# A change to a kernel

A Trainium2 kernel in Tile. Each change is traced through the code before it is run; then its result is given, and at the end why.

## The inputs

From the reference program:

~~~python
D_MODEL = 1024
BATCH = 1
SEQ = 512
DEPTH = 1
SSM_GROUP_CH = 16
SSM_WIDTH = D_MODEL // 2
SSM_GROUPS = SSM_WIDTH // SSM_GROUP_CH
SSM_STATE = 64
DT_MIN = 1e-3
DT_MAX = 1e-1
GMLP_WIDTH = D_MODEL // 2
GMLP_HEADS = 8
GMLP_HEAD_DIM = GMLP_WIDTH // GMLP_HEADS
CHUNK = 128
PROJ_WIDTH = SSM_WIDTH + 2 * GMLP_WIDTH + 2 * D_MODEL
N_EXPERTS = 32
TOP_K = 4
D_EXPERT = D_MODEL
SWIGLU_LIMIT = 7.0
SWIGLU_ALPHA = 1.702
ROUTE_BLOCK = 128
N_MOD = 6
EPS = 1e-6
kernel_name = 'hybrid_s5_gmlp_moe_block'
_first_inputs = setup_inputs
_narrow_inputs = setup_inputs
~~~

The reference program's inputs, by name, type and shape:

~~~text
x: float32 [1, 512, 1024]
c: float32 [1, 1024]
ada_w: float32 [1, 1024, 6144]
ada_b: float32 [1, 6144]
norm1_g: float32 [1, 1024]
w_in: float32 [1, 1024, 3584]
ssm_a_re: float32 [1, 32, 64]
ssm_a_im: float32 [1, 32, 64]
ssm_log_dt: float32 [1, 32]
ssm_b_re: float32 [1, 32, 64, 16]
ssm_b_im: float32 [1, 32, 64, 16]
ssm_c_re: float32 [1, 32, 16, 64]
ssm_c_im: float32 [1, 32, 16, 64]
ssm_d: float32 [1, 512]
ssm_glu_w: float32 [1, 512, 512]
ssm_glu_b: float32 [1, 512]
w_branch_a: float32 [1, 512, 1024]
gmlp_ln_g: float32 [1, 512]
gmlp_ln_b: float32 [1, 512]
gmlp_ws: float32 [1, 8, 128, 128]
gmlp_bs: float32 [1, 8, 128]
w_branch_b: float32 [1, 512, 1024]
w_out: float32 [1, 1024, 1024]
norm2_g: float32 [1, 1024]
router_w: float32 [1, 1024, 32]
router_b: float32 [1, 32]
moe_w_in: float32 [1, 32, 1024, 2048]
moe_b_in: float32 [1, 32, 2048]
moe_w_out: float32 [1, 32, 1024, 1024]
moe_b_out: float32 [1, 32, 1024]
final_g: float32 [1024]
~~~

## The kernel

This version passes the check below. Parts that the changes do not touch are left out, as marked.

~~~python
import math
from contextlib import ExitStack, nullcontext
import concourse.bass as bass
import concourse.tile as tile
from concourse import mybir
from concourse.bass import ds
from concourse._compat import with_exitstack
F32 = mybir.dt.float32
F32R = mybir.dt.float32r
BF16 = mybir.dt.bfloat16
I32 = mybir.dt.int32
U32 = mybir.dt.uint32
AF = mybir.ActivationFunctionType
OP = mybir.AluOpType
MAGIC = 12582912.0
TWO_PI_A = 6.28125
TWO_PI_B = 0.0019350051879882812
TWO_PI_C = 2.0 * math.pi - TWO_PI_A - TWO_PI_B
INV_TWO_PI = 1.0 / (2.0 * math.pi)
LN2_A = 0.693359375
LN2_B = math.log(2.0) - LN2_A
EPS = 1e-6
RSQRT_MAGIC = 1597463007.0
S, D = 512, 1024
NE, TOPK, DE = 32, 4, 1024
SLOT = 32
NBMAX = S // SLOT
LIMIT, ALPHA = 7.0, 1.702
def dap(src, offset, dims):
    return bass.AP(tensor=src.tensor, offset=src.offset + offset, ap=dims)
@with_exitstack
def tile_hybrid_block(ctx: ExitStack, tc: tile.TileContext, x, c, ada_w, ada_b, norm1_g, w_in,
# ... lines 33 to 38 left out
    PS = bass.MemoryType.PSUM
    const = ctx.enter_context(tc.tile_pool(name="const", bufs=1))
    big = ctx.enter_context(tc.tile_pool(name="big", bufs=nh))
    dram = ctx.enter_context(tc.tile_pool(name="dram", bufs=1, space=bass.MemoryType.DRAM))
    front = ExitStack()
    sm = front.enter_context(tc.tile_pool(name="sm", bufs=1))
    sst = ExitStack()
    ssm = sst.enter_context(tc.tile_pool(name="ssm", bufs=1, side="right"))
    wst = ExitStack()
    wsp = wst.enter_context(tc.tile_pool(name="wsp", bufs=3))
    psg = front.enter_context(tc.tile_pool(name="psg", bufs=4, space=PS))
    psm = front.enter_context(tc.tile_pool(name="psm", bufs=4, space=PS))
    def H(shape, dt=F32, name="h"):
        return big.tile(shape, dt, tag="H", name=name)
    def G():
        return psg.tile([128, 512], F32, tag="g", name="g")
    def M():
        return psm.tile([128, 512], F32, tag="m", name="m")
    def dump(name, ap):
        if dbg is not None and name in dbg:
            gp.dma_start(dbg[name], ap)
    jp = sm.tile([128, 128], I32, name="jp")
    gp.iota(jp, pattern=[[1, 128]], base=0, channel_multiplier=-1)
    ident = const.tile([128, 128], F32, name="ident")
    v.tensor_scalar(ident, jp, 0.0, None, op0=OP.is_equal)
    halfpi = const.tile([128, 1], F32, name="halfpi")
    v.memset(halfpi, math.pi / 2)
    iota_c = sm.tile([128, 128], F32, name="iota_c")
    gp.iota(iota_c, pattern=[[1, 128]], base=0, channel_multiplier=0,
            allow_small_or_imprecise_dtypes=True)
    ET = mybir.EngineType
# ... lines 70 to 72 left out
    rt, sml = ssm.tile([128, 128], F32, name="rt"), ssm.tile([128, 34], F32, name="sml")
    rows, cR = sm.tile([64, 128], F32, name="rows"), sm.tile([8, 128], F32, name="cR")
# ... lines 75 to 85 left out
    def quarter_rows(src, offset):
        t = wsp.tile([128, 256], F32, tag="rb", bufs=3, name="rb")
        gp.dma_start(t, dap(src, offset, [[256, 4], [0, 32], [1, 256]]))
        return t
    def ada_load(vec):
        t = []
        for kk in range(4):
            w = H([128, 2, 1024], name="adaw")
            sy.dma_start(w, dap(ada_w, 2 * kk * 128 * 6144 + vec * 1024,
                                [[6144, 128], [128 * 6144, 2], [1, 1024]]))
            t.append(w)
        return t
    def wload(src, width, k0, col, n=4):
        w = H([128, 4, 512], name="wraw")
        for k in range(0, 4, n):
            sy.dma_start(w[:, k:k + n],
                         dap(src, (k0 + k) * 128 * width + col, [[width, 128], [128 * width, n], [1, 512]]))
        return w
    def wloads(src, width, K, col):
        return [wload(src, width, k0, col) for k0 in range(0, K, 4)]
# ... lines 106 to 131 left out
    def rsqrt_steps(dst, ms, pool, n):
        t = pool.tile([128, n], F32, tag="rs_t", bufs=2, name="rs_t")
        u = pool.tile([128, n], F32, tag="rs_u", bufs=2, name="rs_u")
        yield v.tensor_scalar(t, ms, EPS, None, op0=OP.add)
        yield v.tensor_scalar(dst.bitcast(I32), t.bitcast(I32), -0.5, RSQRT_MAGIC, op0=OP.mult, op1=OP.add)
        for _ in range(3):
            yield v.tensor_mul(u, dst, dst)
            yield v.tensor_mul(u, u, t)
            yield v.tensor_scalar(u, u, -0.5, 1.5, op0=OP.mult, op1=OP.add)
            yield v.tensor_mul(dst, dst, u)
    def rsqrt_of(dst, ms, pool, n):
        for _ in rsqrt_steps(dst, ms, pool, n):
            pass
    def split(dst_hi, dst_lo, src, lo=v):
        sc.activation(dst_hi, src, AF.Copy)
        lo.tensor_sub(dst_lo, src, dst_hi)
    later = []
    class Later:
        def __init__(self, engine):
            self.engine = engine
        def __getattr__(self, op):
            return lambda *a, **k: later.append(lambda: getattr(self.engine, op)(*a, **k))
    lv, ls = Later(v), Later(sc)
    def later_run(n):
        for f in later[:n]:
            f()
        del later[:n]
    def tt(shape, name):
        return ssm.tile([128] + list(shape), F32, name=name)
# ... lines 161 to 166 left out
    cT = sm.tile([128, 8], F32, name="cT")
    sc.activation(cT, cps[:, 0:8], AF.Silu)
    vecs = sm.tile([128, 36], F32, name="vecs")
    b0_c, b1_c, g1_c = vecs[:, 0:8], vecs[:, 8:16], vecs[:, 16:24]
    glu_bc, bs_c = vecs[:, 24:28], vecs[:, 28:36]
    are, aim = cols[:, 0:16], cols[:, 16:32]
# ... lines 173 to 187 left out
    ki = ssm.tile([128, 16], I32, name="ki")
# ... lines 189 to 194 left out
    def reduce_angle(dst, src, kt):
        lv.tensor_scalar(kt, src, INV_TWO_PI, MAGIC, op0=OP.mult, op1=OP.add)
        lv.tensor_scalar(kt, kt, MAGIC, None, op0=OP.subtract)
        lv.scalar_tensor_tensor(dst, kt, -TWO_PI_A, src, op0=OP.mult, op1=OP.add)
        lv.scalar_tensor_tensor(dst, kt, -TWO_PI_B, dst, op0=OP.mult, op1=OP.add)
        lv.scalar_tensor_tensor(dst, kt, -TWO_PI_C, dst, op0=OP.mult, op1=OP.add)
        lv.tensor_scalar(dst, dst, -math.pi, math.pi, op0=OP.max, op1=OP.min)
# ... lines 202 to 218 left out
    LB = tt([2, 4, 16], "LB")
    LC = tt([2, 4, 16], "LC")
# ... lines 221 to 224 left out
    def cmul(dr, di, ar, ai, br, bi, p, q):
        lv.tensor_mul(p, ar, br)
        lv.tensor_mul(q, ai, bi)
        lv.tensor_sub(dr, p, q)
        lv.tensor_mul(p, ar, bi)
        lv.tensor_mul(q, ai, br)
        lv.tensor_add(di, p, q)
# ... lines 232 to 254 left out
    CB = tt([2, 4, 16], "CB")
# ... lines 256 to 269 left out
    ssq8, ssq = sm.tile([128, 2, 4], F32, name="ssq8"), sm.tile([128, 4], F32, name="ssq")
# ... lines 271 to 275 left out
    cTr = sm.tile([128, 8, 32], F32, name="cTr")
    ones32 = sm.tile([128, 32], F32, name="ones32")
# ... lines 278 to 281 left out
    rstd1 = sm.tile([128, 4], F32, name="rstd1")
# ... lines 283 to 291 left out
    between = []
    def between_run(n):
        for f in between[:n]:
            f()
        del between[:n]
    def ada_products(vec, w):
        ada_rows[vec] = w, quarter_rows(ada_b, 1024 * vec), quarter_rows(norm2_g, 0) if vec == 4 else None
        a = w[0][:, 0]
        between.append(lambda: v.tensor_scalar(a, a, cT[:, 0:1], None, op0=OP.mult))
        for k in range(1, 8):
            between.append(lambda k=k: v.scalar_tensor_tensor(a, w[k // 2][:, k % 2], cT[:, k:k + 1], a,
                                                              op0=OP.mult, op1=OP.add))
    def ada_sum(w):
        ps = M()
        for q in range(4):
            pe.matmul(ps[32 * q:32 * q + 32, 0:256], ones32, w[0][:, 0, 256 * q:256 * q + 256], start=True, stop=True)
        return ps
    def to_cols(row, name):
        ps = M()
        for j in range(2):
            pe.transpose(ps[:, 128 * j:128 * j + 128], row[:, 128 * j:128 * j + 128], ident)
        col = const.tile([128, 8], F32, name=name)
        v.tensor_copy(col.rearrange("p (q j) -> p q j", j=2),
                      ps[:, 0:256].rearrange("p (j q r) -> p q j r", j=2, q=4)[:, :, :, 0])
        return col
    splits, split_done = [], [0]
    def product(acts, channel_major, evac, raws, lo=gp):
        P = dict(acts=acts, cm=channel_major, evac=evac, ws={}, base=len(splits), n=len(acts) // 2)
        for kp in range(P["n"]):
            splits.append((P, kp, raws[kp // 2][:, 2 * (kp % 2):2 * (kp % 2) + 2, :], lo))
        return P
    def split_to(n):
        for P, kp, raw, lo in splits[split_done[0]:n]:
            whi = wsp.tile([128, 2, 512], F32R, tag="whi", name="whi")
            wlo = wsp.tile([128, 2, 512], F32R, tag="wlo", name="wlo")
            split(whi, wlo, raw, lo)
            P["ws"][kp] = (whi, wlo)
        split_done[0] = max(split_done[0], min(n, len(splits)))
# ... lines 330 to 344 left out
    def step(P, kp, ahead=2, bank=G):
        if kp == 0:
            P["ps"] = [bank() for _ in range(4)]
        split_to(P["base"] + kp + 1 + ahead)
        for m in range(4):
            block(P, kp, m)
    def steps(P, ahead=2, bank=G):
        for kp in range(P["n"]):
            step(P, kp, ahead, bank)
    def expand(dre, dim, coef, xre, xim, tmp, k0, neg):
        def cc(i):
            return coef[:, i, :, k0:k0 + 4].rearrange("p t k -> p k t").unsqueeze(3).to_broadcast([128, 4, 4, 16])
        def xx(a_):
            return a_[:, k0:k0 + 4].unsqueeze(2).to_broadcast([128, 4, 4, 16])
        re, im, p, q = [tmp[:, n].rearrange("p (k t h) -> p k t h", k=4, t=4) for n in range(4)]
# ... lines 360 to 372 left out
    def operators_b(qd):
        expand(Be[qd][0], Be[qd][1], CB, bre, bim, ex[qd][:, 1], 4 * qd, False)
    def transposed_b(qd):
        for a_ in range(2):
            ps = M()
            for j in range(4):
                pe.transpose(ps[:, 128 * j:128 * j + 128], Be[qd][a_][:, j], ident)
            sc.activation(BT[a_][:, 4 * qd:4 * qd + 4].rearrange("p a b -> p (a b)"), ps, AF.Copy)
    def t2(shape=(128, 512), name="t2"):
        return wsp.tile(list(shape), F32, tag="t2", bufs=2, name=name)
# ... lines 383 to 385 left out
    us = dram.tile([512, 4, 128], F32, name="us")
    zs = dram.tile([128, 16, 128], F32, name="zs")
    uT = []
    def evac_u(m, ps):
        if m == 0:
            uT.append(H([128, 4, 4, 128], name="uT"))
        sc.activation(uT[0][:, m], ps.rearrange("p (c t) -> p t c", t=4), AF.Copy)
        if m % 2:
            nc.scalar.dma_start(us[128 * m - 128:128 * m + 128].rearrange("(m p) t c -> p m t c", p=128),
                                uT[0][:, m - 1:m + 1])
    pu = product(hT, True, evac_u, raw_in[0])
# ... lines 397 to 399 left out
    a1, sh1 = sm.tile([128, 8], F32, name="a1"), sm.tile([128, 8], F32, name="sh1")
# ... lines 401 to 422 left out
    def h_in(k):
        hps[k] = ps = M()
        for i in range(4):
            pe.transpose(ps[:, 128 * i:128 * i + 128], xt[i // 2][:, i % 2, 128 * k:128 * k + 128], ident)
    def h_low():
        if low[0]:
            v.tensor_sub(*low[0])
        low[0] = None
    def h_out(k):
        h32 = t2(name="h32")
        v.tensor_scalar(h32, hps[k], a1[:, k:k + 1], sh1[:, k:k + 1], op0=OP.mult, op1=OP.add)
        sc.activation(hT[k][0], h32, AF.Copy)
        h_low()
        low[0] = (hT[k][1], h32, hT[k][0])
# ... lines 437 to 470 left out
        for a_ in range(2):
            gp.memset(Be[qd][a_], 0.0)
    BT = [H([128, 16, 128], name="BT") for _ in range(2)]
# ... lines 474 to 510 left out
    CC = [H([128, 16, 128], name="CC") for _ in range(2)]
    IM = H([128, 16, 4, 32], name="IM")
# ... lines 513 to 543 left out
    raw_in[2] = wloads(w_in, 3584, 8, 1024)
    pgv = product(hT, False, lambda m, ps: sc.activation(gg[1][:, m], ps, AF.Gelu_apprx_tanh), raw_in[2])
    U = H([128, 16, 128], name="U")
    for t in range(4):
        sy.dma_start(U[32 * t:32 * t + 32], dap(us, 128 * t, [[512, 32], [32 * 512, 16], [1, 128]]))
    pidx = ssm.tile([128, 4], F32, name="pidx")
    pi = sm.tile([128, 2], I32, name="pi")
# ... lines 551 to 558 left out
    for qd in range(4):
        qs = slice(4 * qd, 4 * qd + 4)
        expand(CC[0][:, qs], CC[1][:, qs], LC, csel[:, 0], csel[:, 1], ex[qd][:, 0], 4 * qd, True)
    km = H([128, 16, 2, 16], name="km")
    kpv = kps.rearrange("p (k q h) -> p k q h", q=4, h=16)[:, :, 0:4:3]
# ... lines 564 to 575 left out
    def scan_in(qd):
        k0 = 4 * qd
        vps = []
        for a in range(2):
            ps = M()
            for j in range(4):
                pe.matmul(ps[:, 128 * j:128 * j + 128], BT[a][:, k0 + j], U[:, k0 + j], start=True, stop=True)
            vps.append(ps)
        cq, sq = [a[:, k0:k0 + 4].rearrange("p a b -> p (a b)") for a in (ct, st)]
        wk = H([128, 4, 512], name="wk")
# ... lines 586 to 596 left out
        ss = wsp.tile([128, 2, 4, 129], F32, tag="ss", bufs=1, name="ss")
# ... lines 598 to 609 left out
    def scan_out(qd):
        k0, ss = 4 * qd, state[qd]
        ps = M()
        for j in range(4):
            o = ps[:, 128 * j:128 * j + 128]
            pe.matmul(o, IM[:, k0 + j].rearrange("p a b -> p (a b)"), U[:, k0 + j], start=True, stop=False)
            pe.matmul(o, CC[0][:, k0 + j], ss[:, 0, j, 0:128], start=False, stop=False)
            pe.matmul(o, CC[1][:, k0 + j], ss[:, 1, j, 0:128], start=False, stop=True)
        zq = U[:, k0:k0 + 4]
        sc.activation(zq.rearrange("p a b -> p (a b)"), ps, AF.Gelu_apprx_tanh)
        nc.scalar.dma_start(zs[:, k0:k0 + 4], zq)
    sig = {}
    def gate(g, half, raws, lo=gp):
        sig[g, half] = t = H([128, 4, 512], name="sig")
        return product(hT, True, lambda m, ps, t=t: sc.activation(t[:, m], ps, AF.Sigmoid), raws, lo)
    scan_in(0)
    step(pgv, 0)
# ... lines 627 to 646 left out
    rows4 = dram.tile([4, 1024], F32, name="rows4")
    ada_rows = {}
    def ada_row(vec, r):
        between_run(8)
        w, rv, g2_ = ada_rows[vec]
        ps = ada_sum(w)
        if vec == 4:
            v.scalar_tensor_tensor(rv, ps[:, 0:256], 1.0, rv, op0=OP.add, op1=OP.add)
            v.tensor_mul(rv, rv, g2_)
        else:
            v.tensor_add(rv, ps[:, 0:256], rv)
        gp.dma_start(dap(rows4, 1024 * r, [[256, 4], [1, 256]]), rv[0:128:32, :])
        return rv
# ... lines 660 to 667 left out
    bst, mv = sm.tile([128, 4, 6], F32, name="bst"), sm.tile([128, 4, 2], F32, name="mv")
# ... lines 669 to 672 left out
    rstdv = sm.tile([128, 4], F32, name="rstdv")
# ... lines 674 to 689 left out
    for hh in range(4):
        ps = M()
        for j in range(2):
            hd = 2 * hh + j
            hs = slice(64 * hd, 64 * hd + 64)
            o = ps[:, 256 * j:256 * j + 256].rearrange("p (n c) -> p n c", n=4)
            pe.matmul(o, wsr[:, 1, hd], gv[:, :, hs], start=True, stop=True)
            v.scalar_tensor_tensor(gu[:, :, hs], o, bs_c[:, hd:hd + 1], gu[:, :, hs], op0=OP.add, op1=OP.mult)
    step(pg01, 3)
# ... lines 699 to 713 left out
    step(pg10, 2)
    raw_b.append(wloads(w_branch_b, 1024, 4, 512))
    def branch_b(half):
        t = sig[1, half]
        return product(umT, True, lambda m, ps: v.tensor_mul(t[:, m], ps, t[:, m]), raw_b[half])
    pb = [branch_b(0)]
    step(pg10, 3)
# ... lines 721 to 730 left out
    def evac_glu(m, ps):
        t = t2(name="gs")
        sc.activation(t, ps, AF.Sigmoid, bias=glu_bc[:, m:m + 1])
        v.tensor_mul(zt[:, m], t, zt[:, m])
        sc.activation(ahi[:, m], zt[:, m], AF.Copy)
        if low[0]:
            v.tensor_sub(*low[0])
        low[0] = (alo[:, m], zt[:, m], ahi[:, m])
        if m == 3:
            v.tensor_sub(*low[0])
            low[0] = None
# ... lines 742 to 761 left out
    sh2r = ada_row(3, 2)
    pglu = product([(zhi[:, k], zlo[:, k]) for k in range(4)], True, evac_glu, raw_glu)
    pb.append(branch_b(1))
    ada5 = ada_load(5)
    ada_products(5, ada5)
# ... lines 767 to 770 left out
    aT = [(ahi[:, k], alo[:, k]) for k in range(4)]
    pa = [product(aT, True, evac_a(half), raw_a[half], v) for half in range(2)]
    sst.close()
    mc = ctx.enter_context(tc.tile_pool(name="mc", bufs=1, side="right", reuse_waits="tile"))
# ... lines 775 to 785 left out
    qsel = mc.tile([128, 3, 128], F32, bufs=1, name="qsel")
    esel = mc.tile([128, 16], F32, bufs=1, name="esel")
    si = H([128, 4, 128], I32, name="si")
    sf = H([128, 4, 128], name="sf")
    gp.iota(si[:, 0], pattern=[[1, 4], [0, 32]], base=0, channel_multiplier=0)
# ... lines 791 to 805 left out
    acc = dram.tile([S + 64, 1024], F32, name="acc")
    hrow = dram.tile([S, 1024], F32, name="hrow")
    acc4, acc2 = acc.rearrange("t (q d) -> (t q) d", q=4), acc.rearrange("t (q d) -> (t q) d", q=2)
    hrow4, hrow2 = hrow.rearrange("t (q d) -> (t q) d", q=4), hrow.rearrange("t (q d) -> (t q) d", q=2)
    rc = mc.tile([128, 576], F32, name="rc")
# ... lines 811 to 824 left out
    def scale_columns(half):
        for t in raw_o[half]:
            gp.tensor_mul(t, t, g1[:, 512 * half:512 * half + 512].unsqueeze(1).to_broadcast([128, 4, 512]))
    scale_columns(0)
    x2 = []
    for i in range(2):
        t = H([128, 2, 1024], name="x2")
        sy.dma_start(t, dap(x, i * 256 * 1024, [[1024, 128], [128 * 1024, 2], [1, 1024]]))
        x2.append(t)
    step(pa[0], 0)
    cps = M()
# ... lines 836 to 840 left out
    cps = M()
    pe.matmul(cps[:, 0:32], one_row, rb, start=True, stop=True)
    v.tensor_copy(lbias, cps[:, 0:32])
    raw_o.append(wloads(w_out, 1024, 8, 512))
    scale_columns(1)
    W = {}
    def weight_loads():
        for e in range(n_exp):
            W[e] = ([], [])
            for k in range(8):
                t = H([128, 2, 1024], name="wi")
                nc.sync.dma_start(t, dap(moe_w_in, (e * 1024 + 128 * k) * 2048, [[2048, 128], [1, 2048]]))
                W[e][0].append(t)
                yield
            for k in range(4):
                t = H([128, 2, 1024], name="wo")
                nc.sync.dma_start(t, dap(moe_w_out, (e * 1024 + 256 * k) * 1024,
                                         [[1024, 128], [128 * 1024, 2], [1, 1024]]))
                W[e][1].append(t)
                yield
    loads, loaded = weight_loads(), [0]
    def prefetch(upto_):
        while loaded[0] < upto_ and next(loads, 1) is None:
            loaded[0] += 1
    gate2q = mc.tile([128, 256], F32, bufs=1, name="gate2q")
    gate2h = mc.tile([128, 512], F32, bufs=1, name="gate2h")
    for q in range(4):
        nc.scalar.dma_start(gate2q[32 * q:32 * q + 32], dap(rows4, 3072 + 256 * q, [[0, 32], [1, 256]]))
    for q in range(2):
        nc.scalar.dma_start(gate2h[64 * q:64 * q + 64], dap(rows4, 3072 + 512 * q, [[0, 64], [1, 512]]))
    po = [product(mT, False, lambda m, ps, half=half: after_out(half, m, ps), raw_o[half], v) for half in range(2)]
    steps(pa[1], 2, M)
    step(po[0], 0)
    step(po[0], 1)
    tri = sm.tile([128, 128], BF16, name="tri")
    v.tensor_scalar(tri, jp, 0.0, None, op0=OP.is_gt)
    ones = sm.tile([128, 128], BF16, name="ones")
    v.memset(ones, 1.0)
    pidf = sm.tile([128, 3], F32, name="pidf")
    pii = sm.tile([128, 2], I32, name="pii")
# ... lines 881 to 885 left out
    offs = mc.tile([128, 4], F32, name="offs")
# ... lines 887 to 892 left out
    reps = mc.tile([128, 5, 128], F32R, name="reps")
    v.tensor_copy(reps[:, 0].rearrange("p (a b) -> p a b", a=2), ident[:, 0:64].unsqueeze(1).to_broadcast([128, 2, 64]))
    for j in range(4):
        v.tensor_copy(reps[:, 1 + j].rearrange("p (a b) -> p a b", a=4),
                      ident[:, 32 * j:32 * j + 32].unsqueeze(1).to_broadcast([128, 4, 32]))
    rep64, rep32 = [reps[:, 0]], [reps[:, 1 + j] for j in range(4)]
    tok4 = sm.tile([128, 4], F32, name="tok4")
    for i in range(4):
        v.tensor_scalar(tok4[:, i:i + 1], ptok, float(128 * i + 1), None, op0=OP.add)
    hx = wsp.tile([128, 2, 4, 129], F32, tag="ss", bufs=1, name="hx").rearrange("p a b c -> p (a b c)")
    ssq2, rstd2 = sm.tile([128, 2, 4], F32, name="ssq2"), sm.tile([128, 4], F32, name="rstd2")
    lg = sm.tile([128, 4, 32], F32, name="lg")
    lps = {}
    m8, i8 = sm.tile([128, 4, 8], F32, name="m8"), sm.tile([128, 4, 8], U32, name="i8")
    wts, wsum, negm = [sm.tile([128, 4, n], F32, name=m) for n, m in ((4, "wts"), (1, "wsum"), (1, "negm"))]
    mk = hx[:, 512:768].bitcast(BF16).rearrange("p (i k e) -> p i k e", i=4, k=4)
    pos = mc.tile([128, 16], F32, name="pos")
# ... lines 910 to 913 left out
    pos2 = mc.tile([128, 16], F32, name="pos2")
    gp.tensor_copy(iota_l, iota_c)
    def transposes(i, j):
        xx = x2[i // 2][:, i % 2, 512 * j:512 * j + 512]
        ps = M()
        for k in range(4):
            pe.transpose(ps[:, 128 * k:128 * k + 128], xx[:, 128 * k:128 * k + 128], ident)
        xT = wsp.tile([128, 512], F32, tag="t2", bufs=2, name="xT")
        sc.activation(xT, ps, AF.Copy)
        return xT
    def logits(i, j, xT):
        ps = M()
        if j:
            pe.matmul(ps[:, 0:32], ident, lg[:, i], start=True, stop=False)
        for k in range(4):
            pe.matmul(ps[:, 0:32], xT[:, 128 * k:128 * k + 128], rw[:, 4 * j + k], start=(j == k == 0), stop=(k == 3))
        if j:
            lps[i] = ps[:, 0:32]
        else:
            sc.activation(lg[:, i], ps[:, 0:32], AF.Copy)
    def after_out(half, m, ps):
        xx = x2[m // 2][:, m % 2]
        hs = slice(512 * half, 512 * half + 512)
        v.tensor_add(xx[:, hs], ps, xx[:, hs])
        sc.activation(hx[:, 0:512], xx[:, hs], AF.Square, scale=1.0 / 32.0, accum_out=ssq2[:, half, m:m + 1])
        if half:
            nc.sync.dma_start(acc[128 * m:128 * m + 128], xx)
            prefetch(pf[m + 1])
    def norm(i):
        y = rstd2[:, i:i + 1]
        t, u = [sm.tile([128, 1], F32, tag=n, bufs=2, name=n) for n in ("rs1", "rs2")]
        yield v.tensor_scalar(t, ssq2[:, 0, i:i + 1], ssq2[:, 1, i:i + 1], EPS, op0=OP.add, op1=OP.add)
        yield v.tensor_scalar(y.bitcast(I32), t.bitcast(I32), -0.5, RSQRT_MAGIC, op0=OP.mult, op1=OP.add)
        yield v.tensor_scalar(t, t, -0.5, None, op0=OP.mult)
        for _ in range(3):
            yield v.tensor_scalar(u, y, y, t, op0=OP.mult, op1=OP.mult)
            yield v.scalar_tensor_tensor(y, u, 1.5, y, op0=OP.add, op1=OP.mult)
    def choose(i):
        y, ns = rstd2[:, i:i + 1], slice(4 * i, 4 * i + 4)
        yield v.scalar_tensor_tensor(lg[:, i], lps[i], y, lbias, op0=OP.mult, op1=OP.add)
        yield v.max(m8[:, i], lg[:, i])
        yield v.max_index(i8[:, i], m8[:, i], lg[:, i])
        yield v.tensor_tensor(mk[:, i], i8[:, i, 0:4].unsqueeze(2).to_broadcast([128, 4, 32]), i32, op=OP.is_equal)
        sc.activation(negm[:, i], m8[:, i, 0:1], AF.Copy, scale=-1.0)
        sc.activation(wts[:, i], m8[:, i, 0:4], AF.Exp, bias=negm[:, i], accum_out=wsum[:, i])
        sc.activation(rv[:, ns, 0], mk[:, i], AF.Copy, scale=tok4[:, i:i + 1])
    def scaled(i):
        xx = x2[i // 2][:, i % 2]
        h2 = xx if i < 3 else H([128, 1024], name="h2")
        sc.activation(h2, xx, AF.Copy, scale=rstd2[:, i:i + 1])
        nc.scalar.dma_start(hrow[128 * i:128 * i + 128], h2)
    def placed_from(i):
        pps = M()
        for j in range(i):
            for k in range(4):
                pe.matmul(pps[:, 0:32], ones, mk[:, j, k], start=(j == k == 0), stop=False)
        return pps
    def placed(i, pps):
        for k in range(4):
            pe.matmul(pps[:, 0:32], tri, mk[:, i, k], start=(i == k == 0), stop=(k == 3))
    def weights(i):
        ns = slice(4 * i, 4 * i + 4)
        yield v.reciprocal(wsum[:, i], wsum[:, i])
        yield v.tensor_scalar(wts[:, i], wts[:, i], wsum[:, i], None, op0=OP.mult)
        yield v.tensor_copy(w2[:, ns, 0], wts[:, i])
        yield v.tensor_sub(w2[:, ns, 1], wts[:, i], w2[:, ns, 0].bitcast(F32))
        yield v.tensor_mul(rv[:, ns, 1:3], mk[:, i].unsqueeze(2).to_broadcast([128, 4, 2, 32]),
                           w2[:, ns].bitcast(F32).unsqueeze(3).to_broadcast([128, 4, 2, 32]))
    def one_hots(p_, n, i):
        ns = slice(4 * i, 4 * i + 4)
        return v.tensor_tensor(oh[:, ns, 0:n], iota_l[:, 0:n].unsqueeze(1).to_broadcast([128, 4, n]),
                               p_[:, ns].unsqueeze(2).to_broadcast([128, 4, n]), op=OP.is_equal)
    def positions(i, pps):
        ns = slice(4 * i, 4 * i + 4)
        yield v.tensor_mul(pps_e, mk[:, i], pps[:, 0:32].unsqueeze(1).to_broadcast([128, 4, 32]))
        yield v.reduce_sum(pos[:, ns], pps_e, axis=mybir.AxisListType.X)
        yield one_hots(pos, 64, i)
    def later_hots(ch):
        v.tensor_scalar(pos2, pos, float(64 - 128 * ch), None, op0=OP.add)
        for i in range(4):
            one_hots(pos2, 128, i)
    def spread(t, n, i):
        for k in range(4 * i, 4 * i + 4):
            pe.matmul(t[0:n, 0:96], oh[:, k, 0:n], rv[:, k].rearrange("p a e -> p (a e)"),
                      start=(k == 0), stop=(k == 15))
    def chain(*gens):
        for g in gens:
            yield from g
    def in_turn(*gens):
        gens = list(gens)
        while gens:
            gens = [g for g in gens if next(g, in_turn) is not in_turn]
    step(po[0], 2)
    step(po[0], 3)
    prefetch(pf[0])
    xT, pps = {}, {}
    rv = H([128, 16, 3, 32], F32R, name="rx")
    oh = H([128, 16, 128], F32R, name="oh")
    slot_ps = M()
    po[1]["ps"] = [G() for _ in range(4)]
    for kp, m in [(0, m) for m in range(4)] + [(kp, m) for m in range(4) for kp in range(1, 4)]:
        split_to(len(splits) - 3 + (m if kp == 0 else 3))
        if (kp, m) == (3, 3):
            spread(slot_ps, 64, 0)
            in_turn(choose(2), positions(1, pps[1]))
        block(po[1], kp, m)
        if kp == 0:
            xT[m, 0] = transposes(m, 0)
            if m:
                logits(m - 1, 0, xT[m - 1, 0])
        elif kp == 1:
            if m == 0:
                logits(3, 0, xT[3, 0])
            else:
                xT[m - 1, 1] = transposes(m - 1, 1)
                scaled(m - 1)
        elif kp == 2 and m:
            logits(m - 1, 1, xT[m - 1, 1])
            if m > 1:
                pps[m - 2] = placed_from(m - 2)
                placed(m - 2, pps[m - 2])
        elif kp == 3 and m < 3:
            in_turn(*([chain(choose(m - 1), weights(m - 1))] if m else []), norm(m),
                    *([positions(m - 2, pps[m - 2])] if m > 1 else []))
    xT[3, 1] = transposes(3, 1)
    pps[2] = placed_from(2)
    placed(2, pps[2])
    in_turn(norm(3), chain(positions(2, pps[2]), weights(2)))
    logits(3, 1, xT[3, 1])
    spread(slot_ps, 64, 1)
    spread(slot_ps, 64, 2)
    pps[3] = placed_from(3)
    in_turn(choose(3))
    scaled(3)
    placed(3, pps[3])
    in_turn(weights(3), positions(3, pps[3]))
    spread(slot_ps, 64, 3)
    wst.close()
    rt = ctx.enter_context(tc.tile_pool(name="rt", bufs=1, side="right", reuse_waits="tile"))
    tab0, tabp = [rt.tile([128, 1, 32, 3], I32, name=m) for m in ("tab0", "tabp")]
    tab1 = rt.tile([128, 4, 32, 3], I32, name="tab1")
    tabl = dram.tile([18, 128, 96], I32, name="tabl")
    nbt = rt.tile([1, 33], I32, name="nbt")
    nbf = sm.tile([1, 33], F32, name="nbf")
    def tables(t, n, reps, tab, mul, o, ps_, tile_):
        N = tab.shape[1]
        r = tile_("slt")[0:n]
        sc.activation(r, t[0:n, 0:96], AF.Copy)
        ps = ps_()
        for b, rep in enumerate(reps):
            pe.matmul(ps[:, 96 * b:96 * b + 96], rep[0:n], r, start=True, stop=True)
        pv = ps[:, 0:96 * N].rearrange("p (n v e) -> p n v e", n=N, v=3)
        iv, em = [tile_(n).rearrange("p (n e) -> p n e", e=32)[:, 0:N] for n in ("iv", "em")]
        v.tensor_scalar(em, pv[:, :, 0], 0.0, None, op0=OP.is_equal)
        v.tensor_scalar(iv, pv[:, :, 0], mul, offs[:, o:o + 1], op0=OP.mult, op1=OP.add)
        v.scalar_tensor_tensor(tab[:, :, :, 0], em, 8192.0, iv, op0=OP.mult, op1=OP.add)
        v.scalar_tensor_tensor(tab[:, :, :, 1], em, offs[:, o + 1:o + 2], iv, op0=OP.mult, op1=OP.add)
        w_ = tab[:, :, :, 2].bitcast(F32)
        sc.activation(w_, pv[:, :, 1], AF.Copy)
        v.tensor_add(w_, w_, pv[:, :, 2])
    def front_tile(n):
        return sm.tile([128, 96], F32R, name=n) if n == "slt" else sm.tile([128, 64], F32, name=n)
    tables(slot_ps, 64, rep64, tab0, 2.0, 2, M, front_tile)
    cps = M()
    for j in range(4):
        for k in range(4):
            pe.matmul(cps[:, 0:32], ones, mk[:, j, k], start=(j == k == 0), stop=(j == k == 3))
    v.tensor_scalar(nbf[:, 0:32], cps[0:1, 0:32], 1.0 / SLOT, (SLOT - 1) / (2.0 * SLOT), op0=OP.mult, op1=OP.add)
    v.tensor_scalar(nbf[:, 0:32], nbf[:, 0:32], MAGIC, MAGIC, op0=OP.add, op1=OP.subtract)
    v.reduce_max(nbf[:, 32:33], nbf[:, 0:32], axis=mybir.AxisListType.X)
    v.tensor_copy(nbt, nbf)
    later_hots(1)
    ordered.__exit__(None, None, None)
    xab = [rt.tile([128, 512], F32, name=f"xab{a}") for a in range(2)]
    xce = [rt.tile([128, 768], F32, name=f"xce{a}") for a in range(2)]
    gp.memset(xab[0], 0.0)
    if upto < 3:
        front.close()
        return
    front.close()
    mo = ctx.enter_context(tc.tile_pool(name="mo", bufs=2, reuse_waits="tile"))
    pab = ctx.enter_context(tc.tile_pool(name="pab", bufs=1, space=PS, reuse_waits="tile"))
    pcd = ctx.enter_context(tc.tile_pool(name="pcd", bufs=3, space=PS, reuse_waits="tile"))
    pst = ctx.enter_context(tc.tile_pool(name="pst", bufs=2, space=PS, reuse_waits="tile"))
    def mo_tile(n):
        if n == "slt":
            return mo.tile([128, 256], F32, tag="yc", bufs=2, name=n)[:, 0:96].bitcast(F32R)
        return mo.tile([128, 256], F32, tag={"iv": "g", "em": "u"}[n], bufs=1, name=n)[:, 0:128]
    def PT():
        return pst.tile([128, 512], F32, tag="pt", name="pt")
    def gather(dst, rows_, idx, n):
        gp.indirect_dma_start(out=dst, out_offset=None, in_=rows_,
                              in_offset=bass.IndirectOffsetOnAxis(ap=idx, axis=0),
                              bounds_check=n * S - 1, oob_is_err=False)
    nbs = {}
    def gather_first(e):
        nbs[e] = nc.values_load(nbt[0:1, e:e + 1], min_val=0, max_val=NBMAX)
        gather(xab[e % 2], hrow2, tab0[:, 0, e, 0:1], 2)
    def gather_more(e):
        x_ = xce[e % 2]
        with tc.If(nbs[e] > 2):
            gather(x_[:, 0:512], hrow2, tabp[:, 0, e, 0:1], 2)
            with tc.If(nbs[e] > 4):
                gather(x_[:, 512:768], hrow4, tab1[:, 2, e, 0:1], 4)
    def transposed(src, n, tag, bufs, scaled=False, t=None):
        ps = PT()
        for j in range(n):
            pe.transpose(ps[:, 128 * j:128 * j + 128], src[:, 128 * j:128 * j + 128], ident)
        if t is None:
            t = mo.tile([128, 128 * n], F32, tag=tag, bufs=bufs, name=tag)
        if scaled:
            w = 16 * n
            for k in range(8):
                o = 128 * (k % n) + w * (k // n)
                sc.activation(t[:, o:o + w], ps[:, o:o + w], AF.Identity, scale=g2c[:, k:k + 1], bias=sh2c[:, k:k + 1])
        else:
            sc.activation(t, ps[:, 0:128 * n], AF.Copy)
        return t.rearrange("p (a b) -> p a b", a=n)
    def swiglu(p, act):
        g, u, sg = [mo.tile([128, 256], F32, tag=t, bufs=1, name=t) for t in ("g", "u", "s")]
        v.tensor_scalar(g, p[:, 0:256], LIMIT, None, op0=OP.min)
        sc.activation(sg, g, AF.Sigmoid, scale=ALPHA)
        v.tensor_scalar(u, p[:, 256:512], -LIMIT, LIMIT, op0=OP.max, op1=OP.min)
        v.tensor_mul(g, g, sg)
        v.scalar_tensor_tensor(act, u, 1.0, g, op0=OP.add, op1=OP.mult)
        return act
    def biased(o, s_, n, cols_, first=True):
        return pe.matmul(o, s_, bhl[:, n, cols_], start=first, stop=False)
    def acts(n, tag):
        return [mo.tile([128, 256], F32, tag=tag, bufs=n, name="act") for _ in range(n)]
    def ab_up(xT, wi, sel, n, p, between=None):
        for u in range(2):
            biased(p[u], sel[:, 1 + u], n, slice(0, 512))
        for k, u in [(k, u) for k in range(4) for u in range(2)] + [(k, u) for u in range(2) for k in range(4, 8)]:
            if between and (k, u) == (4, 0):
                between()
            for g in range(2):
                pe.matmul(p[u][64 * g:64 * g + 64, :].rearrange("p (a b) -> p a b", a=2),
                          xT[:, k % 4, 64 * (k // 4):64 * (k // 4) + 64],
                          wi[k][:, :, 512 * g + 256 * u:512 * g + 256 * u + 256], start=False, stop=(k == 7))
        return p
    def ab_down(p, aT, j, wo, ks):
        for k in ks:
            for g in range(2):
                pe.matmul(p[64 * g:64 * g + 64, :], aT[:, k % 2, 16 * (k - k % 4):16 * (k - k % 4) + 64],
                          wo[k // 2 + j][:, k % 2, 512 * g:512 * g + 512], start=False, stop=(j == 1 and k == 5))
    def ab_out(pd, aT0, aT1, wo, sel, n, row):
        for u in range(2):
            biased(pd[:, 256 * u:256 * u + 256], sel[:, 1 + u], n, slice(512, 768), u == 0)
        ab_down(pd, aT0, 0, wo, (0, 1))
        aT1 = aT1()
        ab_down(pd, aT0, 0, wo, (4, 5))
        ab_down(pd, aT1, 1, wo, (0, 1, 4, 5))
        y = mo.tile([128, 512], F32, tag="yab", bufs=2, name="yab")
        v.scalar_tensor_tensor(y, pd, row[:, 2:3].bitcast(F32), gate2h, op0=OP.mult, op1=OP.mult)
        give(y, acc2, row[:, 1:2])
    def PC():
        return pcd.tile([128, 512], F32, tag="pc", name="pc")
    def c_up(xT, wi, sel, n, act):
        p = PC()
        biased(p, sel[:, 0], n, slice(0, 512))
        N, w = xT.shape[1], 128 // (8 // xT.shape[1])
        for k in range(8):
            for g in range(4):
                pe.matmul(p[32 * g:32 * g + 32, :].rearrange("p (a b) -> p a b", a=2),
                          xT[:, k % N, w * (k // N):w * (k // N) + 32], wi[k][:, :, 256 * g:256 * g + 256],
                          start=False, stop=(k == 7))
        return swiglu(p, act)
    def c_down(aT, wo, sel, n, row):
        p = PC()
        biased(p[:, 0:256], sel[:, 0], n, slice(512, 768))
        for k in range(8):
            for g in range(4):
                pe.matmul(p[32 * g:32 * g + 32, 0:256], aT[:, k % 2, 32 * (k // 2):32 * (k // 2) + 32],
                          wo[k // 2][:, k % 2, 256 * g:256 * g + 256], start=False, stop=(k == 7))
        y = mo.tile([128, 256], F32, tag="yc", bufs=2, name="yc")
        v.scalar_tensor_tensor(y, p[:, 0:256], row[:, 2:3].bitcast(F32), gate2q, op0=OP.mult, op1=OP.mult)
        give(y, acc4, row[:, 1:2])
    def give(y, rows_, icol):
        gp.indirect_dma_start(out=rows_, out_offset=bass.IndirectOffsetOnAxis(ap=icol, axis=0),
                              in_=y, in_offset=None, compute_op=OP.add)
    def late_cols(e, ib):
        t = mo.tile([128, 3], I32, tag="lc", bufs=1, name="lc")
        gp.dma_start(t, tabl[ds(ib, 1), :, 3 * e:3 * e + 3].rearrange("o p w -> (o p) w"))
        return t
    late = dram.tile([NBMAX, 128, 256], F32, name="late")
    def of(ib):
        return late[ds(ib, 1)].rearrange("o p d -> (o p) d")
    gather_first(0)
    for t in xab[1:] + xce:
        gp.memset(t, 0.0)
    xTs = [mo.tile([128, 512], F32, bufs=1, name=f"xT{a}") for a in range(2)]
    sels = [mo.tile([128, 3, 128], F32R, bufs=1, name=f"sel{a}") for a in range(2)]
    xTl = mo.tile([128, 512], F32, bufs=1, name="xTl")
    last0 = mo.tile([128, 256], F32, bufs=1, name="last0")
    gp.memset(last0, 0.0)
    def start(e):
        if e:
            transposed(xce[e % 2][:, 0:512], 4, None, 1, True, xTl)
        transposed(xab[e % 2], 4, None, 1, True, xTs[e % 2])
        v.tensor_scalar(sels[e % 2], qsel, esel[:, e % 16:e % 16 + 1], None, op0=OP.mult)
    def later_tables(ch):
        t = PT()
        if ch > 1:
            later_hots(ch)
        for i in range(4):
            spread(t, 128, i)
        if ch == 1:
            start(0)
        tab = mo.tile([128, 512], F32, tag="yab", bufs=2, name="tl")[:, 0:384].bitcast(I32) if ch > 1 else None
        tab = tab.rearrange("p (n e w) -> p n e w", n=4, w=3) if ch > 1 else tab1
        tables(t, 128, rep32, tab, 4.0, 0, PT, mo_tile)
        if ch == 1:
            tables(t, 64, rep64, tabp, 2.0, 2, PT, mo_tile)
        gp.dma_start(tabl[4 * ch - 2:4 * ch + 2].rearrange("n p f -> p n f"), tab.rearrange("p n e w -> p n (e w)"))
    ordered = tc.manual_schedule(engines={ET.PE})
    ordered.__enter__()
    later_tables(1)
    with tc.If(nc.values_load(nbt[0:1, 32:33], min_val=0, max_val=NBMAX) > 6):
        for ch in (2, 3, 4):
            later_tables(ch)
    gather_more(0)
    gather_first(1)
    gather_more(1)
    first = dram.tile([1, 96], I32, name="first")
    nc.sync.dma_start(first, tab0[0:1].rearrange("p a e w -> p (a e w)"))
    prefetch(24)
    def expert(e):
        (wi, wo), n, nb = W[e], e // 16, nbs[e]
        x_, xT, sel = xce[e % 2], xTs[e % 2], sels[e % 2]
        xT, xL = [t.rearrange("p (a b) -> p a b", a=4) for t in (xT, xTl)]
        if e + 2 < n_exp:
            gather_first(e + 2)
            gather_more(e + 2)
        act, last = acts(2, "act"), [last0] + acts(2, "actc")
        def up_late():
            with tc.For_i(5, nb, 1) as ib:
                xl = mo.tile([128, 256], F32, tag="yc", bufs=2, name="xl")
                v.memset(xl, 0.0)
                gather(xl, hrow4, late_cols(e, ib)[:, 0:1], 4)
                al = mo.tile([128, 256], F32, tag="yc", bufs=2, name="al")
                c_up(transposed(xl, 2, "xc", 2, True), wi, sel, n, al)
                gp.dma_start(of(ib), al)
        def down_late():
            with tc.For_i(5, nb, 1) as ib:
                al = mo.tile([128, 256], F32, tag="yc", bufs=2, name="al")
                gp.dma_start(al, of(ib))
                c_down(transposed(al, 2, "ac", 3), wo, sel, n, late_cols(e, ib))
        with tc.If(nb > 2):
            if e == 0:
                transposed(x_[:, 0:512], 4, None, 1, True, xTl)
            with tc.If(nb > 3) as four:
                p = ab_up(xL, wi, sel, n, [PC(), PC()])
                for t, a_ in zip(p, last):
                    swiglu(t, a_)
                with tc.If(nb > 4):
                    c_up(transposed(x_[:, 512:768], 2, "xc", 2, True), wi, sel, n, last[2])
                    with tc.If(nb > 5):
                        up_late()
            with four.Else():
                c_up(xL, wi, sel, n, last[0])
        lT = []
        def between():
            lT.append(transposed(last[0], 2, "ac", 3))
            if e + 1 < n_exp:
                start(e + 1)
        p = ab_up(xT, wi, sel, n, [pab.tile([128, 512], F32, tag=f"pu{u}", name="pu") for u in range(2)], between)
        for t, a_ in zip(p, act):
            swiglu(t, a_)
        aT0 = transposed(act[0], 2, "aab", 2)
        with tc.If(nb > 2):
            with tc.If(nb > 3) as four:
                ab_out(PC(), lT[0], lambda: transposed(last[1], 2, "ac", 3), wo, sel, n, tabp[:, 0, e])
                with tc.If(nb > 4):
                    c_down(transposed(last[2], 2, "ac", 3), wo, sel, n, tab1[:, 2, e])
                    with tc.If(nb > 5):
                        down_late()
            with four.Else():
                c_down(lT[0], wo, sel, n, tab1[:, 0, e])
        ab_out(pab.tile([128, 512], F32, tag="pd", name="pd"), aT0, lambda: transposed(act[1], 2, "aab", 2),
               wo, sel, n, tab0[:, 0, e])
        if e + 2 < n_exp:
            prefetch(12 * (e + 3))
    for e in range(n_exp):
        expert(e)
    ordered.__exit__(None, None, None)
    ordered = tc.manual_schedule(engines={ET.DVE, ET.Activation, ET.Pool})
    ordered.__enter__()
    fg = H([128, 1024], name="fg")
    nc.sync.dma_start(fg, dap(final_g, 0, [[0, 128], [1, 1024]]))
    f16 = mo.tile([128, 4, 4], F32, bufs=1, name="fs")
    fs, fr, ft, fu = [f16[:, n] for n in range(4)]
    fin = [H([128, 2, 1024], name="fin") for _ in range(4)]
    for i in range(4):
        nc.sync.dma_start(fin[i][:, 0], acc[128 * i:128 * i + 128])
    def final_rsqrt(r):
        t, u, y = ft[:, r], fu[:, r], fr[:, r]
        yield v.tensor_scalar(t, fs[:, r], EPS, None, op0=OP.add)
        yield v.tensor_scalar(y.bitcast(I32), t.bitcast(I32), -0.5, RSQRT_MAGIC, op0=OP.mult, op1=OP.add)
        yield v.tensor_scalar(t, t, -0.5, None, op0=OP.mult)
        for _ in range(3):
            yield v.tensor_mul(u, y, y)
            yield v.tensor_mul(u, u, t)
            yield v.scalar_tensor_tensor(y, u, 1.5, y, op0=OP.add, op1=OP.mult)
    sq = mo.tile([128, 1024], BF16, tag="g", bufs=1, name="sq")
    def final_square(i):
        sc.activation(sq, fin[i][:, 0], AF.Square, scale=1.0 / 32.0, accum_out=fs[:, i:i + 1])
    def final_mul(i, eng=v, lo=0, hi=1024):
        eng.tensor_mul(fin[i][:, 1, lo:hi], fin[i][:, 0, lo:hi], fg[:, lo:hi])
    def final_out(i, lo=0, hi=1024, eng=None):
        o, r = fin[i][:, 1, lo:hi], fr[:, i:i + 1]
        if eng is sc:
            sc.activation(o, o, AF.Copy, scale=r)
        else:
            v.tensor_scalar(o, o, r, None, op0=OP.mult)
    def final_store(i):
        nc.sync.dma_start(dap(out, i * 128 * 1024, [[1024, 128], [1, 1024]]), fin[i][:, 1])
# ... lines 1331 to 1335 left out
    final_mul(3, gp)
    for _ in zip(range(4), r0):
        pass
    final_mul(1)
# ... lines 1340 to 1350 left out
_INS = ['x', 'c', 'ada_w', 'ada_b', 'norm1_g', 'w_in', 'ssm_a_re', 'ssm_a_im', 'ssm_log_dt',
# ... lines 1352 to 1355 left out
def kernel(**inputs):
    import numpy as np
    import concourse.bacc as bacc
    from concourse.bass_utils import run_bass_kernel_spmd
    nc = bacc.Bacc("TRN2", target_bir_lowering=False, num_devices=1)
    arrays, args = {}, []
    for name in _INS:
        a = np.ascontiguousarray(inputs[name])
        arrays[f"in_{name}"] = a
        args.append(nc.dram_tensor(f"in_{name}", a.shape, mybir.dt.from_np(a.dtype),
                                   kind="ExternalInput").ap())
    args.append(nc.dram_tensor("out", (1, S, D), F32, kind="ExternalOutput").ap())
    with tile.TileContext(nc) as tc:
        tile_hybrid_block(tc, *args)
    r = run_bass_kernel_spmd(nc, [arrays], core_ids=[0])
    return r.results[0]["out"]
~~~

## The check

Each version is built for the chip and then run in the instruction-level simulator with its race detector on. The run must end, and the outputs must be finite and agree with the reference within bounds. A version can fail by a data race, a semaphore race, a deadlock, NaN or inf, wrong values, a read of memory that it has not written, or a refusal by the build. The simulator fills memory that was never written with NaN and refuses most reads of bytes that still belong to an earlier tile. Tile gives a tile its slot at its first write; tiles of one tag take their slots in the order in which the code first writes them, while other ready work may be reordered; a deadlock over slots is found when the kernel is built.

## Change 1, to the kernel above

~~~diff
--- before.py
+++ after.py
@@ -1050,7 +1050,7 @@
     spread(slot_ps, 64, 3)
     wst.close()
     rt = ctx.enter_context(tc.tile_pool(name="rt", bufs=1, side="right", reuse_waits="tile"))
-    tab0, tabp = [rt.tile([128, 1, 32, 3], I32, name=m) for m in ("tab0", "tabp")]
+    tab0, tabp, tabs = [rt.tile([128, 1, 32, 3], I32, name=m) for m in ("tab0", "tabp", "tabs")]
     tab1 = rt.tile([128, 4, 32, 3], I32, name="tab1")
     tabl = dram.tile([18, 128, 96], I32, name="tabl")
     nbt = rt.tile([1, 33], I32, name="nbt")
@@ -1082,6 +1082,7 @@
     v.tensor_scalar(nbf[:, 0:32], nbf[:, 0:32], MAGIC, MAGIC, op0=OP.add, op1=OP.subtract)
     v.reduce_max(nbf[:, 32:33], nbf[:, 0:32], axis=mybir.AxisListType.X)
     v.tensor_copy(nbt, nbf)
+    tables(slot_ps, 64, rep32[0:1], tabs, 4.0, 0, M, front_tile)
     later_hots(1)
     ordered.__exit__(None, None, None)
     xab = [rt.tile([128, 512], F32, name=f"xab{a}") for a in range(2)]
@@ -1208,8 +1209,6 @@
     last0 = mo.tile([128, 256], F32, bufs=1, name="last0")
     gp.memset(last0, 0.0)
     def start(e):
-        if e:
-            transposed(xce[e % 2][:, 0:512], 4, None, 1, True, xTl)
         transposed(xab[e % 2], 4, None, 1, True, xTs[e % 2])
         v.tensor_scalar(sels[e % 2], qsel, esel[:, e % 16:e % 16 + 1], None, op0=OP.mult)
     def later_tables(ch):
@@ -1244,7 +1243,6 @@
         xT, xL = [t.rearrange("p (a b) -> p a b", a=4) for t in (xT, xTl)]
         if e + 2 < n_exp:
             gather_first(e + 2)
-            gather_more(e + 2)
         act, last = acts(2, "act"), [last0] + acts(2, "actc")
         def up_late():
             with tc.For_i(5, nb, 1) as ib:
@@ -1252,46 +1250,55 @@
                 v.memset(xl, 0.0)
                 gather(xl, hrow4, late_cols(e, ib)[:, 0:1], 4)
                 al = mo.tile([128, 256], F32, tag="yc", bufs=2, name="al")
-                c_up(transposed(xl, 2, "xc", 2, True), wi, sel, n, al)
+                c_up(transposed(xl, 2, "xc", 1, True), wi, sel, n, al)
                 gp.dma_start(of(ib), al)
         def down_late():
             with tc.For_i(5, nb, 1) as ib:
                 al = mo.tile([128, 256], F32, tag="yc", bufs=2, name="al")
                 gp.dma_start(al, of(ib))
-                c_down(transposed(al, 2, "ac", 3), wo, sel, n, late_cols(e, ib))
-        with tc.If(nb > 2):
-            if e == 0:
-                transposed(x_[:, 0:512], 4, None, 1, True, xTl)
-            with tc.If(nb > 3) as four:
-                p = ab_up(xL, wi, sel, n, [PC(), PC()])
-                for t, a_ in zip(p, last):
-                    swiglu(t, a_)
-                with tc.If(nb > 4):
-                    c_up(transposed(x_[:, 512:768], 2, "xc", 2, True), wi, sel, n, last[2])
-                    with tc.If(nb > 5):
-                        up_late()
-            with four.Else():
-                c_up(xL, wi, sel, n, last[0])
+                c_down(transposed(al, 2, "ac", 2), wo, sel, n, late_cols(e, ib))
         lT = []
         def between():
-            lT.append(transposed(last[0], 2, "ac", 3))
+            lT.append(transposed(last[0], 2, "ac", 2))
             if e + 1 < n_exp:
                 start(e + 1)
-        p = ab_up(xT, wi, sel, n, [pab.tile([128, 512], F32, tag=f"pu{u}", name="pu") for u in range(2)], between)
-        for t, a_ in zip(p, act):
-            swiglu(t, a_)
-        aT0 = transposed(act[0], 2, "aab", 2)
-        with tc.If(nb > 2):
-            with tc.If(nb > 3) as four:
-                ab_out(PC(), lT[0], lambda: transposed(last[1], 2, "ac", 3), wo, sel, n, tabp[:, 0, e])
-                with tc.If(nb > 4):
-                    c_down(transposed(last[2], 2, "ac", 3), wo, sel, n, tab1[:, 2, e])
-                    with tc.If(nb > 5):
-                        down_late()
-            with four.Else():
-                c_down(lT[0], wo, sel, n, tab1[:, 0, e])
-        ab_out(pab.tile([128, 512], F32, tag="pd", name="pd"), aT0, lambda: transposed(act[1], 2, "aab", 2),
-               wo, sel, n, tab0[:, 0, e])
+        with tc.If(nb > 1) as two:
+            with tc.If(nb > 2):
+                transposed(x_[:, 0:512], 4, None, 1, True, xTl)
+                with tc.If(nb > 3) as four:
+                    p = ab_up(xL, wi, sel, n, [PC(), PC()])
+                    for t, a_ in zip(p, last):
+                        swiglu(t, a_)
+                    with tc.If(nb > 4):
+                        c_up(transposed(x_[:, 512:768], 2, "xc", 1, True), wi, sel, n, last[2])
+                        with tc.If(nb > 5):
+                            up_late()
+                with four.Else():
+                    c_up(xL, wi, sel, n, last[0])
+            p = ab_up(xT, wi, sel, n, [pab.tile([128, 512], F32, tag=f"pu{u}", name="pu") for u in range(2)], between)
+            for t, a_ in zip(p, act):
+                swiglu(t, a_)
+            aT0 = transposed(act[0], 2, "aab", 2)
+            with tc.If(nb > 2):
+                with tc.If(nb > 3) as four:
+                    ab_out(PC(), lT[0], lambda: transposed(last[1], 2, "ac", 2), wo, sel, n, tabp[:, 0, e])
+                    with tc.If(nb > 4):
+                        c_down(transposed(last[2], 2, "ac", 2), wo, sel, n, tab1[:, 2, e])
+                        with tc.If(nb > 5):
+                            down_late()
+                with four.Else():
+                    c_down(lT[0], wo, sel, n, tab1[:, 0, e])
+            ab_out(pab.tile([128, 512], F32, tag="pd", name="pd"), aT0, lambda: transposed(act[1], 2, "aab", 2),
+                   wo, sel, n, tab0[:, 0, e])
+            if e + 2 < n_exp:
+                gather_more(e + 2)
+        with two.Else():
+            if e + 2 < n_exp:
+                gather_more(e + 2)
+            c_up(xT, wi, sel, n, act[0])
+            if e + 1 < n_exp:
+                start(e + 1)
+            c_down(transposed(act[0], 2, "aab", 2), wo, sel, n, tabs[:, 0, e])
         if e + 2 < n_exp:
             prefetch(12 * (e + 3))
     for e in range(n_exp):
~~~

### Trace

1. The diff, hunk by hunk.
 (a) New tile `tabs`, [128,1,32,3] I32 in `rt`.
 (b) A second front call `tables(slot_ps, 64, rep32[0:1], tabs, 4.0, 0, M, front_tile)`. It touches PSUM tag "m" and tiles slt/iv/em of `sm`.
 (c) `start` no longer fills `xTl`.
 (d) `gather_more(e + 2)` leaves the head of `expert`.
 (e) "xc" goes from 2 buffers to 1, and "ac" from 3 to 2.
 (f) The expert body moves under `tc.If(nb > 1) as two`. The `xTl` transpose runs for every e inside `nb > 2`, and `gather_more` comes last.
 (g) A new `two.Else()` does `gather_more`, `c_up(xT…)`, `start(e + 1)`, and `c_down` with `tabs`.

2. Do shapes hold in the new `tables` call? `rep32[0:1]` is a one-element list holding `reps[:, 1]`. `rep[0:n]` is [64,128] and r is [64,96], so the matmul fills ps[:, 0:96]. N = 1 and pv is [128,1,3,32]. iv and em are [128,64] viewed as [128,2,32], cut to one. `tabs[:, :, :, 0]` is [128,1,32], so shapes agree. The engines match the `tab0` call: ACT and DVE read PSUM, PE reads SBUF.

3. Are the values right? `reps[:, 1]` repeats `ident[:, 0:32]` four times, so partition 32g+s receives slot s. Multiplier 4.0 with offs columns 0 and 1 is what `later_tables` uses for `tab1`, also over `rep32` and quarter rows. The lines filling `offs` are left out; the same two columns serve `tab1[:, 0, e]`, a `c_down` row. Slots 0..31 of `slot_ps` come from `one_hots(pos, 64, i)`, so they are present.

4. Is `slot_ps` still there for the second read? Its lifetime extends to that ACT read. Tag "m" has four banks; live at worst are `slot_ps`, the first call's ps, `cps` and the new ps, which makes four. pps[3] and lps[3] had their last readers in `positions(3, …)` and `choose(3)`, earlier. Slots come from a free set: six "m" tiles were already written after `slot_ps` began while it stayed live. The bank count closes this.

5. slt, iv and em have one buffer each. The second slt waits for the first call's matmul, and the second iv/em wait for its DVE readers. All precede it in code, so no cycle forms.

6. Space: `rt` grows by 384 bytes per partition. `mo` shrinks by 1 KiB for "xc" and 1 KiB for "ac". The total cannot be formed from the printed lines, and growth is small.

7. Does "ac" with two buffers deadlock? `lT[0]` stays live until `c_down(lT[0], …)` in `four.Else()`, which code order puts last. Inside the If: `last[1]` takes the second slot and finishes in `ab_out`; `last[2]` takes that slot and finishes in `c_down`; `down_late` takes it again per trip. Peak is two. Would a rotating choice block on `lT`? With three buffers the fourth tile (in `down_late`) would have rotated onto the still-live `lT[0]`; the passing build shows otherwise. "xc" has one live tile at a time: `c_up` consumes the first before `up_late` allocates, and each loop trip consumes its own.

8. Which experts take the Else? nbf is round(cnt/32 + 31/64). cnt = 32 gives 1.484, hence 1; cnt = 33 gives 1.516, hence 2; cnt = 0 gives 0. So Else means at most 32 tokens, all in slots 0..31. One C block suffices.

9. `c_up(xT, …, act[0])`: xT is [128,4,128], N = 4, w = 64. For k = 0 it reads xT[:, 0, 0:32], for k = 5 xT[:, 1, 64:96], for k = 7 xT[:, 3, 64:96]. `xab` holds half g of slot s at partition 64g+s, so the transpose has channel 512g+128j+p at [p, j, 64g+s]. That is channel block k, slots 0..31. The swiglu output puts hidden 256g+c at row 32g+s. After the two-block transpose, `aT[:, k % 2, 32 * (k // 2):…]` is hidden block k, which matches `wo[k // 2][:, k % 2]`. The row table has quarter rows, as `acc4` needs.

10. Empty slots: em = 1 sends column 1 to the spare rows through offs, and the weight is zero. Unwritten gather rows of `xab` keep earlier finite data: `gp.memset(xab[0], 0.0)` and the loop over `xab[1:] + xce` wrote them all.

11. Is `xce` intact when read? `x_` is xce[e%2], the target of gather_more(e+2). In the If branch both transposes of `x_` now precede it in code, so the gather waits on PE. In the Else nb ≤ 1, so nothing reads `x_` at run time. Data for expert e was gathered in e-2 (or before the loop for 0 and 1) under the same `nbs[e] > 2` and `> 4` that guard its reads. `nbs[e + 2]` is loaded by `gather_first` before the branch.

12. `xTl`, formerly written by `start`, is now written by `transposed(x_[:, 0:512], …, xTl)` inside `nb > 2`, just before its only readers there. No other branch reads it. For nb = 2, `between` transposes `last0`, which was zeroed by memset or is finite from an earlier expert; that `lT` is not consumed.

13. `start(e + 1)` appears once on each path: through `between`, and in the Else. It writes the other `xTs` and `sels`, leaving the current pair untouched. Its source xab[(e+1)%2] was gathered in expert e-1. gather_first(e+2) overwrites xab[e%2], whose transpose ran in e-1 on either path.

14. `act[0]` is first written in the If and again in the Else. Could the wait on its slot's earlier occupant stay with the branch not taken? In the Else the DVE write follows its wait on this expert's `c_up` matmuls; the earlier reader is a PE transpose issued before them. PE is in manual order, and the Trainium skill's TensorE page says matmuls start and complete in program order. The order holds regardless. `xTs` has the same protection: ACT waits on a PE transpose that follows the old readers.

15. Dependencies that cross the branch join: wi/wo readers, the accumulating `give`, and `xTs` writes. Accumulating DMAs need a completion wait, since the skill's DMA page says nothing holds the bytes between the read and the write. Tile tracks `acc` through both branches; the old code already wrote `last[0]` and issued `give` in an If/Else pair and used the results after it. PSUM stays at pab 3 + pcd 3 + pst 2 = 8 banks. `two.Else()` directly follows its If.

16. Weighing: no certain fault emerged. The riskiest new access is the Else's use of `act[0]`, whose slot is taken in the sibling branch; DVE's wait on `p` from the ordered PE stream closes it. Next is "ac" with two buffers, closed by a peak of two. Some risk remains in the unseen `offs` lines and the SBUF total. The forecast is that the version passes.

Verdict before the run: it passes the check (chance of passing: 80 in 100).

### Result

The version deadlocked.

~~~text
DeadlockException: Deadlock detected!
Tile ac_3933 (needed by I-3929, BassTileConditionalBlock from kernel.py::1285) is waiting for a slot of tag 'ac' (without tag= or offset=, a tile's tag is its name) of pool 'mo' (bufs=2); only 1 of that tag's slots is held (by ac_3845), but this control-flow block can't start until as many are free as its body uses.
If the tiles on a line above must be live at the same time, raise bufs= for their tag or give some of them another tag.
  line 1375, in kernel: with tile.TileContext(nc) as tc:
~~~

## Trying a fix

The message says that `ac_3933`, needed by the block at line 1285, waits for tag `ac` of `mo` with bufs=2, while `ac_3845` holds one slot. Counted from the hunk header, line 1285 is the second `with tc.If(nb > 4):`. The held tile is `lT[0]`: `between` writes it, and its last use is `c_down(lT[0], ...)` in `four.Else()`, later in code. The block holds two `ac` tiles, for `last[2]` and for `al` in `down_late`. Its start asks for both slots free, whatever is released inside it. So 1 + 2 = 3, and the cut of `"ac", 3` to `"ac", 2` set it off. A repair must supply three slots at all four calls. `"xc", 1` can stay, since no `xc` tile is held across its block.

~~~diff
--- before.py
+++ after.py
@@ -1257,8 +1257,8 @@
                 al = mo.tile([128, 256], F32, tag="yc", bufs=2, name="al")
                 gp.dma_start(al, of(ib))
-                c_down(transposed(al, 2, "ac", 2), wo, sel, n, late_cols(e, ib))
+                c_down(transposed(al, 2, "ac", 3), wo, sel, n, late_cols(e, ib))
         lT = []
         def between():
-            lT.append(transposed(last[0], 2, "ac", 2))
+            lT.append(transposed(last[0], 2, "ac", 3))
             if e + 1 < n_exp:
                 start(e + 1)
@@ -1282,7 +1282,7 @@
             with tc.If(nb > 2):
                 with tc.If(nb > 3) as four:
-                    ab_out(PC(), lT[0], lambda: transposed(last[1], 2, "ac", 2), wo, sel, n, tabp[:, 0, e])
+                    ab_out(PC(), lT[0], lambda: transposed(last[1], 2, "ac", 3), wo, sel, n, tabp[:, 0, e])
                     with tc.If(nb > 4):
-                        c_down(transposed(last[2], 2, "ac", 2), wo, sel, n, tab1[:, 2, e])
+                        c_down(transposed(last[2], 2, "ac", 3), wo, sel, n, tab1[:, 2, e])
                         with tc.If(nb > 5):
                             down_late()
~~~

With three slots, `lT[0]` holds one and two stay free for the `nb > 4` block, as in the passing kernel. The third slot costs 1 KiB per partition. `"xc", 1` still saves 1 KiB against the 384 bytes of `tabs`, so the total of `mo` and `rt` stays below that of the passing kernel. The remaining risk is a second fault in the new branches that this deadlock hid, such as a slot wait in the Else or a wrong value. Chance of passing: 77 in 100.

The patched version passed the check.

The run confirms that three `ac` slots end the deadlock and that no second fault lay behind it; the patched version was not run on a chip. The patch cures the fault for the check and gives up only the 1 KiB that the `ac` cut saved. "A repair must supply three slots at all four calls" is too strong: a separate tag for `lT[0]` would also leave the block no slot held from outside.

## Why change 1 failed

The rule comes from the message: this control-flow block waits at its start until as many slots of the tag are free as its body uses. The message does not print that number; with one of the two "ac" slots free the block still could not start, so its body counted for two. The slot that `lT[0]` holds is freed only by code behind the waiting block. The passing kernel's `"ac", 3` protected these lines: one buffer for `lT[0]` and two for the `nb > 4` body.

On a chip. The build stops while the instructions are being ordered, so no program exists and nothing reaches a chip.

The trace in hindsight. Step 7 went wrong. It listed the right tiles, then reasoned that "`last[2]` takes that slot and finishes in `c_down`; `down_late` takes it again per trip. Peak is two." It counted the live peak tile by tile, as in straight code, and never asked what the `nb > 4` block needs at entry while `lT[0]` is live.

Step 7 used the passing kernel's three buffers only to dismiss slot rotation and did not explain why the third was there. The change cut it while keeping every "ac" tile.

Step 16 repeated "a peak of two" as the closing argument. The same cut on "xc" is different: no "xc" tile is written outside a `tc.If(nb > 4)` body, so none is held when such a block starts, and `"xc", 1` stays in the patched version. The first `nb > 4` body writes two "xc" tiles, one after the other, and builds with that one buffer, so the count of tiles in a body is not always the number of slots it asks for. Step 6's figure of 1 KiB saved per tag is right.

To carry over. When a change lowers bufs for a tag used inside `tc.If` or `tc.For_i` bodies, add the slots held by tiles that outlive the block's entry to those its whole body uses, nested loops included. A tile-by-tile live peak can be too low, because the block waits for its slots at entry. The sum is a bound to stay within, not a proof of failure: the `tc.If(nb > 3)` body of the passing kernel writes three "ac" tiles beside `lT[0]` with three buffers, and it builds, as does the `nb > 4` body with two "xc" tiles and one buffer.
